# A change to a kernel

A Trainium2 kernel in raw Bass. Each change is traced through the code before it is run; then its result is given, and at the end why.

## The inputs

From the reference program:

~~~python
D_MODEL = 1024
BATCH = 1
SEQ = 256
DEPTH = 1
N_HEADS_DIL = 6
N_HEADS_MOBA = 6
N_HEADS_MEM = 4
N_HEADS_MIX = N_HEADS_DIL + N_HEADS_MOBA + N_HEADS_MEM
HEAD_DIM = D_MODEL // N_HEADS_MIX
W_DIL = N_HEADS_DIL * HEAD_DIM
W_MOBA = N_HEADS_MOBA * HEAD_DIM
W_MEM = N_HEADS_MEM * HEAD_DIM
MIX_WIDTH = W_DIL + W_MOBA + W_MEM
IN_WIDTH = 3 * W_DIL + 3 * W_MOBA + W_MEM
DIL_CONFIGS = ((128, 1), (512, 4), (2048, 16))
BAND_BLOCK = 128
MOBA_BLOCK = 256
MOBA_TOPK = 3
MOBA_QBLOCK = 128
MEM_LEN = 256
PEER_HEADS = 8
PEER_NKEYS = 128
PEER_EXPERTS = PEER_NKEYS * PEER_NKEYS
PEER_TOPK = 16
PEER_DKEY = 256
PEER_CHUNK = 128
RMS_EPS = 1e-6
NEG_INF = -1e30
DEPTH_2 = 2
CHUNK = 64
Q_BLOCK = 128
EPS = 1e-6
HEAD_DIM_2 = 64
FOX_HEADS = 8
FOX_W = FOX_HEADS * HEAD_DIM_2
SB_HEADS = 8
SB_W = SB_HEADS * HEAD_DIM_2
MLA_HEADS = 8
MLA_Q_RANK = 384
MLA_KV_RANK = 256
MLA_NOPE = 64
MLA_ROPE = 32
MLA_V = 64
MLA_W = MLA_HEADS * MLA_V
ROPE_BASE = 10000.0
N_BRANCH = 3
def setup_inputs(seed=0):
    out = dict(first_inputs(seed))
    for name, value in second_inputs(seed + 1).items():
        if name != "x":
            out[name + "_2"] = value
    return out
def setup_inputs(seed=0):
    import zlib
    import numpy as np
    out = dict(_drawn_inputs(seed))
    spreads = {}
    factors = {'qg_dil': 4.753,
     'kg_dil': 4.646,
     'qg_moba': 3.911,
     'kg_moba': 4.167,
     'qg_mem': 4.331,
     'kg_mem': 3.908,
     'g_memtok': 3.229,
     'og_dil': 3.725,
     'og_moba': 3.534,
     'og_mem': 4.26,
     'g_ffn': 2.944,
     'g_mix_2': 2.832,
     'b_ada_2': 5.403,
     'g_mla_q_2': 8.0,
     'w_mla_uq_2': 2.874,
     'g_mla_kv_2': 8.0}
    for name, (base, spread) in spreads.items():
        noise = np.random.default_rng([zlib.crc32(name.encode()), seed]).standard_normal(out[name].shape)
        drawn = base * np.exp(spread * noise) if base else spread * noise
        out[name] = jnp.asarray(drawn.astype(out[name].dtype))
    for name, factor in factors.items():
        out[name] = (out[name] * factor).astype(out[name].dtype)
    return out
~~~

## The kernel

This version passes the check below. Parts that the changes do not touch are left out, as marked.

~~~python
import math
from contextlib import ExitStack
import numpy as np
import concourse.bass as bass
from concourse import mybir
F32 = mybir.dt.float32
F32R = mybir.dt.float32r
U32 = mybir.dt.uint32
I32 = mybir.dt.int32
ALU = mybir.AluOpType
ACT = mybir.ActivationFunctionType
AX_X = mybir.AxisListType.X
P = 128
D = 1024
DC = D // P
S = 256
# ... lines 17 to 21 left out
NLAYER = 2
FT = 22
NKEY = 128
LOWEST = -3.0e38
RING = 6
# ... lines 27 to 30 left out
AHEAD = 72
KEPT = 40
ADA_LAST = 24
S_QK = 0
# ... lines 35 to 37 left out
S_VM = S_MEM_V + MEM_V
S_OUT1 = S_VM + W_IN_V // 2
S_PQ = S_OUT1 + W_OUT1
S_PEER = S_PQ + PEER_Q
# ... lines 42 to 48 left out
PEER_HALVES = PQ_HALVES + 2 * PEER_SLOTS
L_QL, L_KVL, L_F, L_KR, L_FQK, L_FV, L_SQK, L_SV, L_UQ, L_UK, L_UV, L_GATE, L_WO, L_OUT, L_FFN, L_SLOTS = (
    int(x) for x in np.cumsum([0, 3, 2, 1, 2, 8, 4, 8, 4, 4, 2, 2, 24, 12, 8, 3 * FT]))
# ... lines 52 to 58 stand in the diff
R_V, R_MEM_K = W_IN_QK, W_IN_QK + W_IN_V
FIRST_ROWS = [r + j for r, n in ((0, W_IN_QK), (R_MEM_K, MEM_K), (R_V, 4), (R_MEM_K + MEM_K, MEM_V), (R_V + 4, 4))
              for j in range(n)]
assert len(FIRST_ROWS) == S_OUT1
T_QK, T_MEM, T_V, T_MEM_V, T_VM, T_PQ, T_KEYS, T_LAYER = (
# ... lines 64 to 77 left out
assert L_TILES % 2 == 0
PLAIN_BANK = (3, 5)
W_MIX, W_FFN, L_WIDE = 0, 1, 2
# ... lines 81 to 86 stand in the diff
def nth_product(jj):
    return sum(br != 0 for br, _ in WO_TURN[:jj])
def evicted_before(t):
    if any(t - first in (0, 1) for first in AFTER_TOKENS):
        return t - 3
    return t - 1
HEADS1, HEADS2, SBH = 16, 16, 8
FOX, BREAK, LATENT = range(3)
UNITS = [(r // 2, 2 * k + r % 2) for k in range(4) for r in range(6)]
NUNIT = len(UNITS)
def nth_soft(u):
    return sum(br != BREAK for br, _ in UNITS[:u])
def nth_break(u):
    return sum(br == BREAK for br, _ in UNITS[:u])
# ... lines 101 to 105 left out
PAIR_CHUNK = (0, 1, 2, 6, 7, 3, 4, 5)
# ... lines 107 to 153 left out
V_GMIX, V_GMEM, V_GQK, V_OG, V_GFFN, V_C, V_GFIN, V_B2, V_LAYER = (
# ... lines 155 to 157 left out
VN = V_LAYER + NLAYER * VL_COLS
def build(nc, stream, consts, early, vecs, x_in, mem_in, keys_in, pos_in, cond_in, sel_in, ada_in, out):
    with ExitStack() as ctx:
        def sb(name, shape, dt=F32):
            return ctx.enter_context(nc.sbuf_tensor(name, shape, dt))
        def sem(name):
            return ctx.enter_context(nc.semaphore(name))
        ring = sb("ring", [P, RING, 1024])
        xT_at = nc.sbuf_base
        xT = sb("xT", [P, DC, S])
        uT_at = nc.sbuf_base
        uT = sb("uT", [P, DC, S])
        cst = sb("cst", [P, C_KEEP])
        vec = sb("vec", [P, VN])
# ... lines 172 to 189 left out
        root, rstd = roots[:, 0, :], roots[:, 1, :]
# ... lines 191 to 223 left out
        oT = cut(8, S)
# ... lines 225 to 227 left out
        x_scaled, p_scaled = oT, qk[:, 0:DC, :]
# ... lines 229 to 320 left out
        bank = [ctx.enter_context(nc.psum_tensor(f"bank{i}", [P, 512], F32)) for i in range(8)]
# ... lines 322 to 326 left out
        slot_begun = sem("slot_begun")
# ... lines 328 to 341 left out
        x_normed = sem("input_normed_chunk_ready")
# ... lines 343 to 347 left out
        og_sq = sem("head_pair_squared")
        og_sum = sem("group_square_sums_ready")
        og_root = sem("group_root_ready")
        og_chunk = sem("group_normed_chunk_ready")
# ... lines 352 to 358 left out
        tile_full = sem("tile_full")
        tile_out = sem("tile_evicted")
        score_full = sem("score_full")
        score_read = sem("score_read")
# ... lines 363 to 369 left out
        mix_full = sem("mix_full")
# ... lines 371 to 425 left out
        wide_root = sem("wide_root_ready")
# ... lines 427 to 447 left out
        silu_done = sem("silu_done")
        up_full = sem("ffn_up_full")
# ... lines 450 to 455 stand in the diff
            return parts[:, h % 4, :].rearrange("p (c m) -> p c m", c=4)[:, :, 0:8]
        def forget_weights(h):
# ... lines 458 to 463 left out
        def pair_chunk(u):
            br, h = UNITS[u]
            return {FOX: 0, LATENT: 4, BREAK: 8}[br] + h // 2
# ... lines 467 to 475 left out
        def _(sp):
            for k in range(4):
                sp.dma_start(xT[:, 2 * k:2 * k + 2, :], x_in[:, 2 * k:2 * k + 2, :]).then_inc(x_loaded[k], 16)
            for s in range(2):
                sp.dma_start(ring[:, s, :], stream[s]).then_inc(loaded[s], 16)
            sp.dma_start(memT, mem_in).then_inc(mem_loaded, 16)
            for s in range(2, RING):
                sp.dma_start(ring[:, s, :], stream[s]).then_inc(loaded[s], 16)
            sp.dma_start(erl, early).then_inc(early_loaded, 16)
            sp.dma_start(cst[:, 512:C_KEEP], consts[:, 512:C_KEEP]).then_inc(cst_loaded, 16)
            sp.dma_start(cond[:, :], cond_in).then_inc(cond_loaded, 16)
            sp.dma_start(pos_i[:, :], pos_in).then_inc(pos_loaded, 16)
            nfirst = (S_PEER // RING) - 1
            for n in range(RING, 5 * RING):
                sp.wait_ge(slot_begun, n + 2 - RING)
                row = FIRST_ROWS[n] if n < S_OUT1 else n
                sp.dma_start(ring[:, n % RING, :], stream[row]).then_inc(loaded[n % RING], 16)
            with sp.Fori(5, 1 + nfirst) as it:
                for s in range(RING):
                    sp.wait_ge(slot_begun, it * RING + (s + 2 - RING))
                    sp.dma_start(ring[:, s, :], stream[it * RING + s]).then_inc(loaded[s], 16)
            sp.wait_ge(mix_taken, M_OUT1)
            sp.dma_start(keysT, keys_in).then_inc(keys_loaded, 16)
            sp.dma_start(x_kept, xT[:, :, :]).then_inc(inputs_put, 16)
            sp.wait_ge(cond_ready, 1)
            sp.dma_start(cond_kept, cond[:, :]).then_inc(inputs_put, 16)
            def refill(it, s, row):
                sp.wait_ge(slot_begun, it * RING + (s + 2 - RING))
                sp.dma_start(ring[:, s, :], stream[row]).then_inc(loaded[s], 16)
# ... lines 505 to 512 left out
            def put_act(i):
                sp.wait_ge(gelu_done, i + 2)
                sp.dma_start(acts_kept[:, i - KEPT, :], act2[:, i % 2, :]).then_inc(act_put[i % 2], 16)
            def acts_return(g):
                rows = slice(g * BACK, (g + 1) * BACK)
                for side in range(2):
                    sp.wait_ge(act_put[side], (AHEAD - KEPT) // 2 * 16)
                sp.wait_ge(w_ready, (g + 1) * BACK)
                sp.dma_start(G[:, rows, :], acts_kept[:, rows, :]).then_inc(acts_back[g], 16)
            first, put, last = S_PEER // RING, (S_PEER + KEPT + 6) // RING, (S_PEER + 2 * AHEAD) // RING
# ... lines 523 to 527 left out
            for n in range(put * RING, last * RING):
# ... lines 529 to 532 left out
                if k == AHEAD + 8:
                    sp.wait_ge(pg_full, S // 4)
                    sp.dma_start(cond[:, :], cond_kept).then_inc(inputs_back, 16)
                    sp.dma_start(xT[:, :, :], x_kept).then_inc(inputs_back, 16)
                if k >= AHEAD + 14 and (k - AHEAD - 14) % BACK == 0 and (k - AHEAD - 14) // BACK < len(acts_back):
                    acts_return((k - AHEAD - 14) // BACK)
            for s in range(RING):
                refill(last, s, row_of(last * RING + s))
            with sp.Fori(last + 1, S_LAYER // RING) as it:
                for s in range(RING):
                    refill(it, s, it * RING + s)
            with sp.Fori(0, NLAYER) as l:
                for n in range(L_SLOTS):
                    sp.wait_ge(slot_begun, l * L_SLOTS + (S_LAYER + n + 2 - RING))
# ... lines 547 to 553 stand in the diff
        def _(pe):
            def slot(n, uses=0):
                pe.wait_ge(loaded[n % RING], (uses + (n // RING + 1)) * 16)
                return ring[:, n % RING, :]
# ... lines 558 to 561 left out
            def linear(n, t, src, kc, uses=0, width=P, fresh=None, begun=1):
                w = slot(n, uses)
                b = free_bank(t)
                for c in range(kc):
                    if fresh is not None:
                        pe.wait_ge(fresh[0], fresh[1] + (c + 1))
                    m = pe.matmul(b[0:width, 0:S], w[:, c * width:(c + 1) * width], src[:, c, :],
                                  start=c == 0, stop=c == kc - 1)
                    if c == 0:
                        m.then_inc(slot_begun, begun)
                m.then_inc(tile_full, 1)
                return m
            def tokens_major(n, b0, src, kc, per, width, uses=0):
                for c in range(kc):
                    if c % per == 0:
                        w = slot(n + c // per, uses)
                    for tt in range(2):
# ... lines 579 to 581 left out
                        if c % per == 0 and tt == 0:
                            m.then_inc(slot_begun, 1)
                m.then_inc(tile_full, 2)
# ... lines 585 to 605 left out
            def passes(h, before, outs, u, l, fresh=None, width=P, unread=0, ended=1):
                pe.wait_ge(lo_ready, before + (h + 1))
                for c in range(4):
# ... lines 609 to 611 left out
                    o, first, last = outs(cc)
                    if fresh is not None:
                        pe.wait_ge(fresh[0], fresh[1] + (cc + 1))
                    m = pe.matmul(o, hi, u(cc), start=first, stop=False)
                    if c == 0 and h % 2 == 0:
                        m.then_inc(slot_begun, 1)
                    if c == 0 and h % 2 and unread:
                        m.then_inc(slot_begun, unread)
# ... lines 620 to 630 left out
            def scaled_chunk(n, c, j, src, stage):
                pe.wait_ge(times_gain, stage * DC + (c + 1))
                m = pe.matmul(bank[j][:, 0:S], ring[:, (n + j) % RING, c * P:(c + 1) * P], src[:, c, :],
                              start=c == 0, stop=c == DC - 1)
                return m
            pe.wait_ge(bias_ready, 1)
            for _ in range(10):
                pe.matmul(bank[3][:, 0:P], wgt2[:, 0, 0:P], wgt2[:, 0, 0:P], start=True, stop=True)
            pe.wait_ge(ones_loaded, 16)
            for c in range(DC):
# ... lines 641 to 661 stand in the diff
                        m = passes(h, 0, lambda c: (b[:, 0:S], c == 0, c == DC - 1),
                                   lambda c: u_hi[:, c, :], lambda c: x_lo[:, c, :],
                                   (nlo_chunk, 0) if j == QK_PLAIN else None)
                    m.then_inc(tile_full, 1)
                else:
                    linear(S_QK + j, T_QK + j, memT, DC)
# ... lines 668 to 672 left out
            def scores(a):
                qt, kt, _, full, _, h = heads1[a]
                if a >= 2:
                    pe.wait_ge(score_read, a - 1)
# ... lines 677 to 705 left out
            begun = {kind: 0 for kind in pieces}
            def project_values(kind):
# ... lines 708 to 710 left out
                if kind != "mem":
                    if k == 0:
                        pe.wait_ge(tile_out, t)
                    for c in (2 * k, 2 * k + 1):
# ... lines 715 to 717 left out
                        for tt in range(2):
                            o, rows = bank[tt][:, 0:width], slice(tt * P, (tt + 1) * P)
                            m = pe.matmul(o, u_hi[:, c, rows], hi, start=c == 0, stop=False)
                            if tt == 0 and c % 2 == 0:
                                m.then_inc(slot_begun, 1)
# ... lines 723 to 726 left out
                    if c == DC - 1:
                        m.then_inc(tile_full, 2)
# ... lines 729 to 732 left out
                for c in range(k * per, (k + 1) * per):
                    for tt in range(2):
# ... lines 735 to 737 left out
                        if c % per == 0 and tt == 0:
                            m.then_inc(slot_begun, 1)
                if c == DC - 1:
                    m.then_inc(tile_full, 2)
            def group_sum(o, pairs):
                for p in pairs:
# ... lines 744 to 749 stand in the diff
                    pe.wait_ge(pnorm_ready, 8)
                if a < 16:
                    scores(a)
                if a == 0:
                    pair_sum(7)
                for kind in FILL.get(a, ()):
                    project_values(kind)
# ... lines 757 to 780 stand in the diff
                if c == DC - 1:
# ... lines 782 to 790 stand in the diff
            for j in range(4):
                mix_part(j, PAIR_CHUNK[5:8], False, True)
            for j in range(4, 8):
                mix_part(j, PAIR_CHUNK, True, True)
# ... lines 795 to 798 left out
            slot(S_PQ)
            slot(S_PQ + 1)
            for j in range(PQ_PLAIN):
                for c in range(DC):
                    m = scaled_chunk(S_PQ, c, j, p_scaled, 1)
                    if c == 0:
                        m.then_inc(slot_begun, 1)
# ... lines 806 to 810 left out
                m.then_inc(tile_full, 1)
            for j in range(PQ_PLAIN, PEER_Q):
# ... lines 813 to 817 left out
                m.then_inc(tile_full, 1)
            pe.wait_ge(keys_loaded, 16)
            pe.wait_ge(tile_out, T_KEYS)
            for j in range(8):
# ... lines 822 to 827 left out
                m.then_inc(tile_full, 1)
# ... lines 829 to 836 left out
            def sum_half(h, before, wi, first, tokens=(0, 1)):
# ... lines 838 to 840 left out
                for tt in tokens:
# ... lines 842 to 846 left out
                    if tt == 0 and h % 2 == 0:
                        m.then_inc(slot_begun, 1)
# ... lines 849 to 867 left out
            def expert_sum(i, k, turns, experts=6, slots=12):
                first = i == 0 and isinstance(turns, int)
# ... lines 870 to 928 left out
            for l in range(NLAYER):
# ... lines 930 to 1045 left out
                soft0, break0, unit0 = l * HEADS2, l * SBH, l * NUNIT
# ... lines 1047 to 1052 left out
                def unit_scores(u):
                    br, h = UNITS[u]
                    pe.wait_ge(score_read, unit0 + (HEADS1 + max(0, u - 1)))
# ... lines 1056 to 1072 left out
                def unit_turn(u):
                    o = bank[4 + u % 2]
                    if u < 2:
                        pe.wait_ge(pt_copied, soft0 + HEADS1)
                    elif UNITS[u - 2][0] == BREAK:
                        pe.wait_ge(ex_ready, break0 + (nth_break(u - 2) + 1))
                    else:
                        pe.wait_ge(pt_copied, soft0 + (HEADS1 + nth_soft(u - 2) + 1))
# ... lines 1081 to 1089 left out
                    pe.wait_ge(prob_ready, soft0 + (HEADS1 + a + 1))
# ... lines 1091 to 1093 left out
                def unit_values(u):
                    br, h = UNITS[u]
# ... lines 1096 to 1099 left out
                    else:
                        a = nth_soft(u)
                        pe.wait_ge(pt_copied, soft0 + (HEADS1 + a + 1))
                        v, pt, done = f_v if br == FOX else m_v, pt_sb[:, a % 2, :], pv_full
                    if u % 2 == 0:
                        pe.wait_ge(out_taken, l * (NUNIT // 2) + (8 + max(0, u // 2 - 1)))
# ... lines 1106 to 1110 left out
                def branch_out(jj):
                    y = WO_TURN[jj][0] * 4
                    passes(LH_WO + jj, before,
                           lambda c: (bank[wo_bank(jj)][:, 0:S], c % 4 == 0, c % 4 == 3),
                           lambda c: y_hi[:, y + c % 4, :], lambda c: y_lo[:, y + c % 4, :]).then_inc(mix_full, 1)
                def branch_out_ahead(jj):
                    pe.wait_ge(tile_out, tiles + (T_LAYER + LT_GATE + NUNIT - 1 + jj))
                    pe.wait_ge(out_taken, l * (NUNIT // 2) + (8 + LAST_FOX // 2 + 1))
                    branch_out(jj)
                for s in range(NUNIT + 3):
                    if s < NUNIT:
                        unit_scores(s)
                        gate_logits(s)
                    if 0 <= s - 2 < NUNIT:
                        unit_turn(s - 2)
                    for u in (s - 4, s - 3):
                        if 0 <= u < NUNIT and u + steps_to_values(u) == s:
                            unit_values(u)
                    if s == NUNIT:
# ... lines 1130 to 1139 stand in the diff
                def out_halves(j, halves, fresh=None):
                    for h in halves:
                        m = passes(LH_OUT + 2 * j + h, before,
                                   lambda c: (bank[out_bank(j)][:, 0:S], c == 0, c == DC - 1),
                                   lambda c: m_hi[:, c, :], lambda c: m_lo[:, c, :], fresh)
                    return m
                def out_chunks(j, chunks, begun=0):
                    for c in chunks:
# ... lines 1148 to 1153 left out
                        if c == 0:
                            m.then_inc(slot_begun, 1)
                        m = pe.matmul(o, hi, m_lo[:, c, :], start=False, stop=False)
                        if c == chunks[0] and begun:
                            m.then_inc(half_begun, begun)
# ... lines 1159 to 1165 left out
                out_chunks(0, range(6, 8)).then_inc(mix_full, 1)
                out_chunks(1, range(6, 8), 2).then_inc(mix_full, 1)
                for j in range(2, 8):
                    pe.wait_ge(mix_taken, mixed + (M_OUT1 + 24 + j - 3))
                    out_halves(j, (0, 1)).then_inc(mix_full, 1)
# ... lines 1171 to 1178 left out
                def ffn_up(f, k, more, before, fresh=None):
                    if f >= 2:
                        pe.wait_ge(silu_done, more + (f - 1))
                    ffn_in(k, 2 * (f % 2), before, fresh).then_inc(g_full, 1)
# ... lines 1183 to 1195 left out
                pe.wait_ge(wide_root, l * L_WIDE + 2)
# ... lines 1197 to 1204 left out
            for c in range(DC):
                pe.wait_ge(sq_chunk, NLAYER * L_WIDE * DC + (c + 1))
# ... lines 1207 to 1209 left out
        def _(act):
            def evict(t, dst, more=0, func=ACT.Copy, scale=1.0, bias=0.0, width=S, rows=P, at=None):
                act.wait_ge(tile_full, more + (t + 1))
                src = bank[t % 2 if at is None else at][0:rows, 0:width]
                return act.activation(dst, src, func, scale=scale, bias=bias).then_inc(tile_out, 1)
            def square(dst, src, scale=D ** -0.5):
                return act.activation(dst, src, ACT.Square, scale=scale)
            def inverse_root_of(dst, log, src, scale=1.0):
                act.activation(log, src, ACT.Ln, scale=scale, bias=small[:, 0:1])
                act.drain()
                return act.activation(dst, log, ACT.Exp, scale=-0.5)
# ... lines 1221 to 1231 left out
            act.dma_start(vec[:, :], vecs).then_inc(vec_loaded, 16)
            act.preload_act_table_set("natural_log_exp_and_others")
            for c in range(DC):
                if c % 2 == 0:
                    act.wait_ge(x_loaded[c // 2], 16)
                square(sq[:, c, :], xT[:, c, :]).then_inc(x_sq, 1)
            act.wait_ge(bias_ready, 1)
            act.wait_ge(x_sum, 1)
            inverse_root_of(rstd[:, 0:S], root[:, 0:S], bank[2][:, 0:S]).then_inc(x_root, 1)
# ... lines 1241 to 1245 left out
            for c in range(DC):
                act.wait_ge(x_normed, c + 1)
                act.activation(u_hi[:, c, :], uT[:, c, :], ACT.Copy).then_inc(nhi_chunk, 1)
            def pair_root(p):
# ... lines 1250 to 1253 left out
                inverse_root_of(r, r, bank[6 + p % 2][:, :], 1.0 / HD).then_inc(proot_ready, 1)
            for j in range(1, W_IN_QK + MEM_K):
# ... lines 1256 to 1258 left out
                if j == 2:
                    act.wait_ge(tile_out, T_QK + 2)
# ... lines 1261 to 1264 left out
                if j == QK_PLAIN:
                    act.wait_ge(mem_sum, 1)
                    inverse_root_of(wgt2[:, 1, :], wgt2[:, 0, :], bank[2][:, 0:S]).then_inc(mem_root, 1)
# ... lines 1268 to 1287 left out
            def copy(a):
# ... lines 1289 to 1292 left out
                act.activation(pt_sb[:, a % 2, 0:w], bank[4][:, 0:w], ACT.Copy).then_inc(pt_copied, 1)
            def square_pair(p):
                act.wait_ge(out_taken, p + 1)
                square(og_sqs[:, p, :], oT[:, PAIR_CHUNK[p], :], 1.0).then_inc(og_sq, 1)
            for a in range(16 + 2):
# ... lines 1298 to 1303 left out
                for h in VALUE_HALVES.get(a, ()):
                    value_high(h, h == DC + 3)
                if a >= 2:
# ... lines 1307 to 1316 stand in the diff
            inverse_root_of(wgt2[:, 1, :], wgt2[:, 0, :], bank[4][:, 0:S], 1.0 / 384).then_inc(og_root, 1)
            for c in range(DC):
                act.wait_ge(mix_taken, c + 1)
                square(sq[:, c, :], xT[:, c, :]).then_inc(p_sq, 1)
                act.activation(p_scaled[:, c, :], xT[:, c, :], ACT.Copy, scale=vec[:, V_GFFN + c:V_GFFN + c + 1])\
# ... lines 1322 to 1331 left out
            inverse_root_of(token_inv[:, :], token_root[:, :], bank[3][:, S:S + 2]).then_inc(inv_ready, 1)
            query_high(1)
            for c in range(DC):
                act.wait_ge(p_normed, c + 1)
                act.activation(u_hi[:, c, :], memT[:, c, :], ACT.Copy).then_inc(nhi_chunk, 1)
# ... lines 1337 to 1374 left out
            def last_columns(n):
                last = hot_j[n % 4][:, 2:4, :].rearrange("p a b -> p (a b)")
                act.activation(last, last, ACT.Relu, scale=-1.0, bias=1.0).then_inc(col_last, 1)
# ... lines 1378 to 1381 left out
            for i in range(KEPT // 6 * 6 - 6, KEPT):
# ... lines 1383 to 1388 left out
                if i == TURN_AT:
# ... lines 1390 to 1392 left out
                    act.activation(pickT[:, 2, :], bank[3][:, 0:S], ACT.Copy).then_inc(turn_out, 1)
# ... lines 1394 to 1475 left out
            for l in range(NLAYER):
# ... lines 1477 to 1491 left out
                done, step, at, last = (y_bank, y_step, 0, NKEY) if l == 0 else (d_bank, d_step, 3 * (l - 1), l * FT)
# ... lines 1493 to 1575 left out
                def unit_exps(u):
# ... lines 1577 to 1585 left out
                    act.wait_ge(max_ready, soft0 + (HEADS1 + a + 1))
                    act.wait_ge(pt_full, soft0 + (HEADS1 + max(0, a - 2)))
# ... lines 1588 to 1592 left out
                def unit_copy(u):
# ... lines 1594 to 1596 left out
                    act.wait_ge(pt_full, soft0 + (HEADS1 + a + 1))
                    act.wait_ge(pv_full, soft0 + (HEADS1 + max(0, a - 1)))
                    act.activation(pt_sb[:, a % 2, 0:384], bank[4 + u % 2][:, 0:384], ACT.Copy).then_inc(pt_copied, 1)
                def pair_high(u):
                    if UNITS[u][0] == BREAK:
                        act.wait_ge(sbpv_full, break0 + (nth_break(u) + 1))
                    else:
                        act.wait_ge(pv_full, soft0 + (HEADS1 + nth_soft(u) + 1))
# ... lines 1605 to 1633 left out
                def gate_pair(k):
                    br, j = WO_TURN[2 * k]
                    g = gates[:, 8 * br + j:8 * br + j + 2, :].rearrange("p a b -> p (a b)")
                    act.activation(g, g, ACT.Sigmoid).then_inc(gate_ready, 1)
                def merged_high(c):
                    act.wait_ge(merged_ready, l * DC + (c + 1))
                    act.activation(m_hi[:, c, :], merged[:, c, :], ACT.Copy).then_inc(mhi_chunk, 1)
# ... lines 1641 to 1644 left out
                gate_pair(1)
                gate_pair(2)
                for h in range(5, 24):
# ... lines 1648 to 1656 stand in the diff
                weight_high(LH_OUT + 2)
                merged_high(6)
                merged_high(7)
                weight_high(LH_OUT + 3)
                def high_input(c):
                    act.wait_ge(x_chunk, wide + (DC + c + 1))
                    act.activation(f_hi[:, c, 0:S], xT[:, c, :], ACT.Identity, scale=small[:, 48 + c:49 + c])\
# ... lines 1664 to 1700 left out
            act.preload_act_table_set("natural_log_exp_and_others")
            keep_sums(0, d_bank, 3 * (NLAYER - 1) + 1)
            keep_sums(1, d_bank, 3 * (NLAYER - 1) + 3)
# ... lines 1704 to 1709 stand in the diff
            def low_half(n, h, before):
                pool.wait_ge(hi_ready, before + (h + 1))
                pool.tensor_tensor(part_lo[:, h % 4, :], ring[:, n % RING, (h % 2) * 512:(h % 2 + 1) * 512],
# ... lines 1713 to 1746 left out
            def late_modulations():
                used = NLAYER * ADA - ADA_EARLY - ADA_LAST + 1
                pool.wait_ge(mix_full, M_OUT1 + L_MIX)
# ... lines 1750 to 1756 left out
            for l in range(NLAYER):
                pool.wait_ge(x_chunk, l * (L_WIDE * DC) + 1)
                pool.memset(fq[HD:HD + 1, :, :], 1.0).then_inc(rows_set, 1)
                if l == 0:
                    for n in range(4):
                        pool.dma_start(ada_first[:, n, :], ada_in[NLAYER * ADA - ADA_LAST + n])\
                            .then_inc(first_loaded[n], 16)
                for c in range(1, DC - 1):
                    pool.wait_ge(sq_chunk, l * (L_WIDE * DC) + (DC + c + 1))
                    m = pool.tensor_tensor(sq[:, 0, :], sq[:, 0, :], sq[:, c, :], ALU.add)
                    if c < DC - 2:
                        pool.drain()
# ... lines 1769 to 1774 stand in the diff
                return v.scalar_tensor_tensor(dst, src, gain, r, ALU.mult, ALU.mult).then_inc(done, 1)
            inv_rows = bank[2][:, S:2 * S]
            v.memset(wgt2[:, 0, 0:P], 0.0)
# ... lines 1778 to 1780 left out
            for c in range(DC):
                if c % 2 == 0:
                    v.wait_ge(x_loaded[c // 2], 16)
                v.tensor_scalar(x_scaled[:, c, :], xT[:, c, :], vec[:, V_GMIX + c:V_GMIX + c + 1], None, ALU.mult)\
                    .then_inc(times_gain, 1)
            for lo, n in ((0, 3), (6, 3), (12, 2)):
                g = vec[:, V_GQK + lo:V_GQK + lo + n]
# ... lines 1788 to 1801 left out
            def pair_squares_of_heads(p):
                v.wait_ge(tile_out, T_QK + 2 * p + 2)
                pair = qk[:, 2 * p:2 * p + 2, :].rearrange("p a b -> p (a b)")
                v.tensor_tensor(pairsq[:, p, :], pair, pair, ALU.mult).then_inc(psq_ready, 1)
# ... lines 1806 to 1815 left out
            for j in range(2):
                v.wait_ge(tile_full, T_QK + j + 1)
                v.tensor_tensor(qk[:, j, :], bank[j][:, 0:S], rstd[:, 0:S], ALU.mult).then_inc(tile_out, 1)
            v.drain()
            pair_squares_of_heads(0)
            for c in range(DC):
                v.wait_ge(nhi_chunk, c + 1)
                v.tensor_tensor(x_lo[:, c, :], uT[:, c, :], u_hi[:, c, :], ALU.subtract).then_inc(nlo_chunk, 1)
# ... lines 1824 to 1859 left out
            def top(a):
# ... lines 1861 to 1874 left out
                m.then_inc(score_read, 1)
# ... lines 1876 to 1892 left out
            def take(p):
                v.wait_ge(pv_full, 2 * p + 2)
                v.tensor_copy(oT[:, PAIR_CHUNK[p], :], bank[6 + p % 2][:, 0:S]).then_inc(out_taken, 1)
            def take_group(g):
                r, pairs = ((rstd[:, 0:S], (0, 1, 2)), (rstd[:, S:2 * S], (3, 4)), (wgt2[:, 1, :], (5, 6, 7)))[g]
                v.wait_ge(og_root, g + 1)
                for p in pairs:
                    c = PAIR_CHUNK[p]
                    normed(oT[:, c, :], oT[:, c, :], vec[:, V_OG + c:V_OG + c + 1], r, og_chunk)
            for a in range(16 + 4):
# ... lines 1903 to 1907 left out
                    value_low(h)
                if a >= 5 and a % 2:
# ... lines 1910 to 1916 stand in the diff
            v.wait_ge(pos_loaded, 16)
            ang, kf, t1 = tab[:, 2, :], tab[:, 3, :], tab[:, 4, :]
# ... lines 1919 to 1944 left out
            for j in range(M_OUT1):
                v.wait_ge(mix_full, j + 1)
                v.tensor_tensor(xT[:, j, :], bank[j][:, 0:S], xT[:, j, :], ALU.add).then_inc(mix_taken, 1)
# ... lines 1948 to 1957 left out
            def scale_query(j):
                v.wait_ge(tile_full, T_PQ + j + 1)
                v.tensor_tensor(qry[:, j, :], bank[j][:, 0:S], rstd[:, 0:S], ALU.mult).then_inc(tile_out, 1)
# ... lines 1961 to 2182 left out
            for l in range(NLAYER):
# ... lines 2184 to 2280 left out
                soft0, break0, unit0 = l * HEADS2, l * SBH, l * NUNIT
                def unit_top(u):
                    v.wait_ge(score_full, unit0 + (HEADS1 + u + 1))
                    br, h = UNITS[u]
# ... lines 2285 to 2295 left out
                    v.wait_ge(exp_done, soft0 + (HEADS1 + max(0, a - 2)))
# ... lines 2297 to 2302 left out
                    m.then_inc(score_read, 1)
# ... lines 2304 to 2306 left out
                def unit_mid(u):
# ... lines 2308 to 2320 left out
                    v.wait_ge(exp_done, soft0 + (HEADS1 + a + 1))
# ... lines 2322 to 2335 left out
                def take_pair(u):
                    br, h = UNITS[u]
                    if br == BREAK:
                        v.wait_ge(sbpv_full, break0 + (nth_break(u) + 1))
                    else:
                        v.wait_ge(pv_full, soft0 + (HEADS1 + nth_soft(u) + 1))
                    at = pair_chunk(u)
                    v.wait_ge(yhi_ready, l * (NUNIT // 2) + (u // 2 + 1))
# ... lines 2344 to 2348 left out
                for s in range(NUNIT + 5):
# ... lines 2350 to 2355 left out
                    for u in (s - 5, s - 4):
                        if 0 <= u < NUNIT and u % 2 and u + steps_to_values(u) + 1 == s:
                            take_pair(u)
                    if 0 <= s - 1 < NUNIT:
                        unit_mid(s - 1)
                    if s <= NUNIT:
                        weight_low(LH_GATE + 2 * s + (3 if s < NUNIT else 2))
                mixed = l * L_MIX
                def merged_low(c):
                    v.wait_ge(mhi_chunk, l * DC + (c + 1))
                    v.tensor_tensor(m_lo[:, c, :], merged[:, c, :], m_hi[:, c, :], ALU.subtract)\
                        .then_inc(mlo_chunk, 1)
                weight_low(LH_WO + 3)
                for jj in range(24):
# ... lines 2370 to 2377 stand in the diff
                    dst = merged[:, j, :] if br == 0 else prod[:, jj % 2, :]
                    v.tensor_tensor(dst, bank[wo_bank(jj)][:, 0:S], gates[:, 8 * br + j, :], ALU.mult).then_inc(mix_taken, 1)
                    if br:
                        v.drain()
                        m = v.tensor_tensor(merged[:, j, :], merged[:, j, :], prod[:, jj % 2, :], ALU.add)
                        if br == 1:
                            m.then_inc(merged_ready, 1)
                weight_low(LH_OUT + 2)
                merged_low(DC - 2)
                merged_low(DC - 1)
                weight_low(LH_OUT + 3)
                def add_out(j):
                    v.wait_ge(mix_full, mixed + (M_OUT1 + 24 + j + 1))
# ... lines 2391 to 2412 left out
                v.wait_ge(wide_root, l * L_WIDE + 2)
                weight_low(LH_FFN + 5)
                def scale_gate(f, more):
# ... lines 2416 to 2418 left out
                    v.tensor_tensor(act2[:, f % 2, :], b[:, 0:S], rstd[:, 0:S], ALU.mult).then_inc(gate_scaled, 1)
# ... lines 2420 to 2466 left out
                if l == 0:
                    vl, n = V_LAYER + (NLAYER - 1) * VL_COLS, ADA - ADA_LAST
                    v.tensor_tensor(mod[:, NLAYER - 1, n:ADA], mod[:, NLAYER - 1, n:ADA],
                                    vec[:, vl + VL_BADA + n:vl + VL_BADA + ADA], ALU.add)
                    v.drain()
                    v.scalar_tensor_tensor(gmod[:, NLAYER - 1, 8:16], mod[:, NLAYER - 1, 32:40], 1.0,
                                           vec[:, vl + VL_GFFN:vl + VL_GFFN + 8], ALU.add, ALU.mult)
                    v.drain()
                if l < NLAYER - 1:
                    gains(l + 1)
                for c in range(DC):
                    if c % 2 == 0:
                        v.wait_ge(sums_turned, (l + 1) * 4 + (c // 2 + 1))
                    v.scalar_tensor_tensor(xT[:, c, :], bank[TURNED[c // 2]][:, (c % 2) * S:(c % 2 + 1) * S],
# ... lines 2481 to 2487 stand in the diff
    k, m = w.shape
    return w.reshape(k // P, P, m).transpose(1, 0, 2).reshape(P, -1)
def weight_stream(i):
# ... lines 2491 to 2498 left out
    def chunks(w, per):
# ... lines 2500 to 2607 left out
~~~

## The check

Each version is built for the chip and then run in the instruction-level simulator with its race detector on. The run must end, and the outputs must be finite and agree with the reference within bounds. A version can fail by a data race, a semaphore race, a deadlock, NaN or inf, wrong values, a read of memory that it has not written, or a refusal by the build. The simulator fills memory that was never written with NaN and refuses most reads of bytes that still belong to an earlier tile. The race detector takes semaphore waits and drains, with what follows from them, as order. Queue order serves between TensorE's matmuls and transposes, except in the row-tile case below; on another engine it does not order a compute instruction's write after an earlier compute instruction's read, whatever the distance. It also counts as data races, when nothing orders them, two engines on one PSUM bank and 32-partition quadrant, reads included; two matmuls from different row tiles of one tiling mode into one bank and quadrant; and two Pool instructions in which different Q7 cores both read or both write the same 16 partitions, the cores being counted from each operand's start partition. A wait on an engine's compute instruction covers its earlier compute instructions. Most reads of SBUF or PSUM bytes last written under another tensor's name are refused, padding included.

## Change 1, to the kernel above

~~~diff
--- before.py
+++ after.py
@@ -52,7 +52,9 @@
 R_F, R_FQK, R_FV, R_KR, R_QL, R_KVL, R_SQK = (int(x) for x in np.cumsum([0, 1, 8, 4, 2, 3, 2]))
 LAYER_ROWS = [r + j for r, n in ((R_QL, 3), (R_KVL, 2), (R_F, 1), (R_KR, 2), (R_FQK, 8), (R_FV, 4),
                                  (R_SQK, L_SLOTS - R_SQK)) for j in range(n)]
-WO_TURN = [(br, 2 * pair + j) for pair in range(4) for br in (0, 2, 1) for j in range(2)]
+WO_TURN = [(br, 2 * pair + j) for br, pair in ((0, 0), (2, 0), (0, 1), (1, 0), (2, 1), (1, 1)) for j in range(2)]
+WO_TURN += [(br, 2 * pair + j) for pair in (2, 3) for br in (0, 2, 1) for j in range(2)]
+WO_EARLY = 6
 LAYER_ROWS[L_WO:L_WO + 12] = [L_WO + br * 4 + j // 2 for br, j in WO_TURN[::2]]
 NSLOT = S_LAYER + NLAYER * L_SLOTS
 assert S_LAYER % RING == 0 and L_SLOTS % RING == 0
@@ -81,6 +83,8 @@
 BANK_FV, BANK_SV, BANK_UV = 4, 6, 4
 AFTER_TOKENS = (LT_SQK, LT_UQ, LT_GATE)
 def wo_bank(jj):
+    if jj == WO_EARLY - 1:
+        return 3
     return jj if jj < 2 else 4 + (jj - 2) % 4
 def out_bank(j):
     return wo_bank(24 + j)
@@ -450,6 +454,8 @@
         h_ready = sem("ffn_hidden_ready")
         d_step = sem("ffn_down_step")
         fin_ready = sem("final_ready")
+        fin_pool = sem("final_last_chunks_ready_by_gpsimd")
+        fin_gained = sem("final_last_chunks_times_gain")
         stored = sem("stored")
         block = ctx.enter_context(nc.Block())
         def forget_columns(parts, h):
@@ -547,7 +553,10 @@
                     sp.dma_start(ring[:, n % RING, :], stream[l * L_SLOTS + (S_LAYER + LAYER_ROWS[n])])\
                         .then_inc(loaded[n % RING], 16)
             for pair in range(4):
-                sp.wait_ge(fin_ready, pair * 2 + 2)
+                if pair < 3:
+                    sp.wait_ge(fin_ready, pair * 2 + 2)
+                else:
+                    sp.wait_ge(fin_pool, 1)
                 sp.dma_start(out[:, pair * 2:pair * 2 + 2, :], uT[:, pair * 2:pair * 2 + 2, :]).then_inc(stored, 16)
             sp.wait_ge(stored, 64)
         @block.tensor
@@ -641,21 +650,18 @@
                 pe.wait_ge(x_sq, c + 1)
                 m = sum_squares(bank[2][:, 0:S], c, c == 0, c == DC - 1)
             m.then_inc(x_sum, 1)
-            slot(S_QK)
-            slot(S_QK + 1)
-            for c in range(DC):
-                m = scaled_chunk(S_QK, c, 0, x_scaled, 0)
-                if c == 0:
-                    m.then_inc(slot_begun, 1)
-                if c == DC - 1:
-                    m.then_inc(tile_full, 1)
-                m = scaled_chunk(S_QK, c, 1, x_scaled, 0)
-            m.then_inc(tile_full, 1)
+            for j in range(2):
+                slot(S_QK + j)
+                for c in range(DC):
+                    m = scaled_chunk(S_QK, c, j, x_scaled, 0)
+                    if c == 0:
+                        m.then_inc(slot_begun, 1)
+                m.then_inc(tile_full, 1)
             for j in range(2, W_IN_QK + MEM_K):
                 if j == W_IN_QK:
                     pe.wait_ge(mem_normed, 1)
                 if j < QK_PLAIN:
-                    linear(S_QK + j, T_QK + j, uT, DC, fresh=(x_normed, 0) if j == 2 else None, begun=2 if j == 2 else 1)
+                    linear(S_QK + j, T_QK + j, uT, DC, fresh=(x_normed, 0) if j == 2 else None)
                 elif j < W_IN_QK:
                     b = free_bank(T_QK + j)
                     for h in (2 * (j - QK_PLAIN), 2 * (j - QK_PLAIN) + 1):
@@ -744,6 +750,17 @@
                     pe.wait_ge(og_sq, p + 1)
                     m = pe.matmul(o, ONES, og_sqs[:, p, :], start=p == pairs[0], stop=p == pairs[-1])
                 m.then_inc(og_sum, 1)
+            def mix_part(j, chunks, first, last):
+                w = slot(S_OUT1 + j)
+                for i, c in enumerate(chunks):
+                    if j == 0:
+                        pe.wait_ge(og_chunk, PAIR_CHUNK.index(c) + 1)
+                    m = pe.matmul(bank[j][:, 0:S], w[:, c * P:(c + 1) * P], oT[:, c, :],
+                                  start=first and i == 0, stop=last and i == len(chunks) - 1)
+                    if i == 0 and last:
+                        m.then_inc(slot_begun, 1)
+                if last:
+                    m.then_inc(mix_full, 1)
             pe.wait_ge(pnorm_ready, 3)
             for a in range(16 + 3):
                 if a == 6:
@@ -757,24 +774,17 @@
                 if a == 12:
                     group_sum(bank[5][:, 0:S], (0, 1, 2))
                 if a == 15:
-                    group_sum(bank[5][:, S:2 * S], (3, 4))
+                    group_sum(bank[1][:, 0:S], (3, 4))
                 if 0 <= a - 2 < 16:
                     turn(a - 2)
                 if 0 <= a - 3:
                     if a - 3 in (0, 6, 10):
                         pe.wait_ge(tile_out, {0: T_V, 6: T_MEM_V, 10: T_VM}[a - 3] + 2)
                     values(a - 3)
-            def mix_part(j, chunks, first, last):
-                w = slot(S_OUT1 + j)
-                for i, c in enumerate(chunks):
-                    if j == 0:
-                        pe.wait_ge(og_chunk, PAIR_CHUNK.index(c) + 1)
-                    m = pe.matmul(bank[j][:, 0:S], w[:, c * P:(c + 1) * P], oT[:, c, :],
-                                  start=first and i == 0, stop=last and i == len(chunks) - 1)
-                    if i == 0 and last:
-                        m.then_inc(slot_begun, 1)
-                if last:
-                    m.then_inc(mix_full, 1)
+                if a == 18:
+                    pe.wait_ge(og_root, 2)
+                if a >= 17:
+                    mix_part(a - 17, PAIR_CHUNK[0:3], True, False)
             def mixed_sum(c):
                 pe.wait_ge(p_sq, c + 1)
                 m = token_sums(bank[3][:, S:2 * S], c, c == 0, c == DC - 1)
@@ -782,9 +792,9 @@
                     m.then_inc(p_sum, 1)
             pe.wait_ge(tile_out, T_PQ)
             pe.wait_ge(score_read, 16)
-            for j in range(4):
+            for j in range(2, 4):
                 mix_part(j, PAIR_CHUNK[0:3], True, False)
-                if j == 1:
+                if j == 2:
                     group_sum(bank[4][:, 0:S], (5, 6, 7))
             for j in range(4):
                 mix_part(j, PAIR_CHUNK[3:5], False, False)
@@ -1130,10 +1140,11 @@
                         branch_out_ahead(0)
                 branch_out_ahead(1)
                 pe.wait_ge(out_taken, l * (NUNIT // 2) + (8 + LAST_BREAK // 2 + 1))
-                branch_out(2)
-                branch_out(3)
+                pe.wait_ge(score_read, unit0 + (HEADS1 + NUNIT))
+                for jj in range(2, WO_EARLY):
+                    branch_out(jj)
                 pe.wait_ge(out_taken, l * (NUNIT // 2) + (8 + NUNIT // 2))
-                for jj in range(4, 24):
+                for jj in range(WO_EARLY, 24):
                     if jj >= 6:
                         pe.wait_ge(mix_taken, mixed + (M_OUT1 + jj - 3))
                     branch_out(jj)
@@ -1307,10 +1318,12 @@
                     copy(a - 2)
                 if a >= 6 and a % 2 == 0:
                     square_pair((a - 6) // 2)
+                if a == 14:
+                    act.wait_ge(og_sum, 1)
+                    inverse_root_of(rstd[:, 0:S], root[:, 0:S], bank[5][:, 0:S], 1.0 / 384).then_inc(og_root, 1)
                 if a == 16:
                     act.wait_ge(og_sum, 2)
-                    inverse_root_of(rstd[:, 0:S], root[:, 0:S], bank[5][:, 0:S], 1.0 / 384).then_inc(og_root, 1)
-                    inverse_root_of(rstd[:, S:2 * S], root[:, S:2 * S], bank[5][:, S:2 * S], 1.0 / 256).then_inc(og_root, 1)
+                    inverse_root_of(rstd[:, S:2 * S], root[:, S:2 * S], bank[1][:, 0:S], 1.0 / 256).then_inc(og_root, 1)
             square_pair(6)
             square_pair(7)
             act.wait_ge(og_sum, 3)
@@ -1648,9 +1661,9 @@
                     weight_high(LH_WO + h)
                     if h % 2 and h <= 21:
                         gate_pair((h + 1) // 2)
-                    if h in (9, 15, 21):
-                        merged_high((h - 9) // 3)
-                        merged_high((h - 9) // 3 + 1)
+                    if h in (11, 15, 21):
+                        for c in {11: (0, 1), 15: (2, 3), 21: (4, 5)}[h]:
+                            merged_high(c)
                 act.preload_act_table_set("natural_log_exp_and_others")
                 weight_high(LH_OUT)
                 weight_high(LH_OUT + 1)
@@ -1704,6 +1717,9 @@
             keep_sums(3, d_step, NLAYER * FT)
             for c in range(DC):
                 square_chunk(c, NLAYER * L_WIDE * DC)
+            for c in range(DC - 2, DC):
+                m = act.activation(uT[:, c, :], xT[:, c, :], ACT.Copy, scale=vec[:, V_GFIN + c:V_GFIN + c + 1])
+            m.then_inc(fin_gained, 1)
             take_wide_root(NLAYER * L_WIDE + 1)
         @block.gpsimd
         def _(pool):
@@ -1769,6 +1785,11 @@
                 m.then_inc(sq_added, 1)
                 if l == 0:
                     late_modulations()
+            pool.wait_ge(fin_gained, 1)
+            pool.wait_ge(wide_root, NLAYER * L_WIDE + 1)
+            for c in range(DC - 2, DC):
+                m = pool.tensor_tensor(uT[:, c, :], uT[:, c, :], rstd[:, 0:S], ALU.mult)
+            m.then_inc(fin_pool, 1)
         @block.vector
         def _(v):
             def normed(dst, src, gain, r, done):
@@ -1910,7 +1931,7 @@
                     take((a - 5) // 2)
                 if 2 <= a < 10:
                     modulation_early(a - 2)
-                if a == 17:
+                if a == 16:
                     take_group(0)
             take_group(1)
             take_group(2)
@@ -2370,8 +2391,8 @@
                     br, j = WO_TURN[jj]
                     if jj >= 2:
                         weight_low(LH_WO + jj + 2)
-                    if jj >= 8 and jj % 6 in (2, 3):
-                        merged_low((jj - 8) // 6 * 2 + jj % 2)
+                    if jj in (10, 11, 14, 15, 20, 21):
+                        merged_low({10: 0, 14: 2, 20: 4}[jj - jj % 2] + jj % 2)
                     v.wait_ge(mix_full, mixed + (M_OUT1 + jj + 1))
                     if jj % 2 == 0:
                         v.wait_ge(gate_ready, l * 12 + (jj // 2 + 1))
@@ -2481,7 +2502,7 @@
                                            vec[:, 40 + c:41 + c], xT[:, c, :], ALU.mult, ALU.add).then_inc(x_chunk, 1)
                 v.drain()
             v.wait_ge(wide_root, NLAYER * L_WIDE + 1)
-            for c in range(DC):
+            for c in range(DC - 2):
                 v.scalar_tensor_tensor(uT[:, c, :], xT[:, c, :], vec[:, V_GFIN + c:V_GFIN + c + 1], rstd[:, 0:S],
                                        ALU.mult, ALU.mult).then_inc(fin_ready, 1)
 def feature_tile(w):
~~~

### Trace

1. Hunks in order.
- `WO_TURN` is reordered and `WO_EARLY = 6` is new. `LAYER_ROWS` follows.
- `wo_bank(5)` becomes 3 (it was 7).
- Semaphores `fin_pool` and `fin_gained` are added.
- SP stores output pair 3 after `fin_pool`.
- PE: tiles 0 and 1 are no longer interleaved, and `begun=2` is gone.
- PE: `mix_part` is defined earlier. The (3, 4) group sum goes to bank 1. `mix_part(0)` and `(1)` run at a=17 and 18, leaving j=2, 3 for the later loop.
- PE: `branch_out(2..5)` run before the full `out_taken` wait.
- ACT: first group root at a=14, second at a=16 from bank 1. `merged_high` moves to h=11, 15, 21. ACT writes `uT` chunks 6, 7.
- Pool multiplies those chunks by `rstd`.
- DVE: `take_group(0)` at a=16, `merged_low` at jj 10, 11, 14, 15, 20, 21, final loop over six chunks.

2. `WO_TURN` by hand: jj 0,1 = br0 j0,1; 2,3 = br2 j0,1; 4,5 = br0 j2,3; 6,7 = br1 j0,1; 8,9 = br2 j2,3; 10,11 = br1 j2,3. Then 12-17 and 18-23 keep the pattern 0,2,1. Each (br, j) occurs once, br0 first and br1 last for each j. `WO_TURN[::2]` gives 12 rows, and jj, jj+1 share a row. The stream matches.

3. Does `merged_ready` still count chunks in order? br1 comes at 6,7,10,11,16,17,22,23 with j=0..7, so count c+1 means chunk c.

4. Is `prod[:, jj % 2]` overwritten before its add has read it? jj=2 adds from slot 0, then jj=3 drains. jj=6 writes slot 0 later still, and jj=8 follows the drain of jj=7. `merged[2]`, written at jj=4, is read at jj=8 after several drains. No unordered pair on DVE.

5. Do the moved splits deadlock? ACT at h=11 has issued halves through 11, then needs `merged_ready` 2, set at DVE jj=7. DVE has by then asked only for `weight_low(LH_WO + 9)`. DVE jj=10 asks for half 12, which ACT issues after `merged_high(0)` and `(1)`; `merged_low(0)` then finds its count. At h=15 ACT needs count 4, from jj=11, which needs half 13. PE's pass 11 needs `mix_taken` for jj 0..7 only. DVE jj=14 needs half 16, after `merged_high(2)` and `(3)`. h=21 needs count 6 from jj=17; jj=20 needs half 22, next on ACT. The low order 0,1,2,3,4,5 then 6,7 equals the high order. No cycle.

6. Gates: jj=4 waits for `gate_ready` 3, from `gate_pair(2)`, issued before the h loop. jj=6 needs `gate_pair(3)`, at h=5. `gate_pair` and DVE both index by `WO_TURN`.

7. Are `y` inputs ready for jj 2..5? `y = br * 4`, and `pair_chunk` places FOX at 0, LATENT at 4, BREAK at 8. br2 is thus BREAK and br0 FOX. Waiting for `LAST_BREAK // 2 + 1` covers both, since the last FOX pair (9) precedes pair 10. LATENT is first read at jj=6, after `8 + NUNIT // 2`.

8. Banks for jj 2..5 are 4, 5, 6, 3. The attention pair banks follow 6 + pair parity in the printed first stage; the layer's own lines are left out. With that parity bank 6 holds pair 10, already taken, and bank 7 holds pair 11, not written early. Bank 3 is a score bank; the new wait `score_read >= unit0 + (HEADS1 + NUNIT)` covers every score of the layer. jj=6 (bank 4) waits for three taken tiles, jj=0..2. jj=9 (bank 7) waits after all pairs. `out_bank` uses indices from 24, unchanged.

9. Can PE stall on `lo_ready` before the last pair is taken? Half 4 is made at DVE jj=2, after the unit loop. Unit 23's values are issued by PE before these passes, so DVE gets there.

10. Tiles 0 and 1: `slot_begun` now reads 1, 2, 3 as slots 0, 1, 2 begin. SP's load n=6 waits for 2, which slot 1's first matmul gives. By the Trainium skill's TensorE page matmuls start and complete in program order, so slot 0 has been read. The dropped `begun=2` is compensated by the +1 at j=1. DVE reads bank 0 while PE fills bank 1.

11. Bank 1 at a=15: `project_values` writes banks 0 and 1. PE waited at a=13 (`a - 3 == 10`) for `tile_out >= T_VM + 2`, the last value tiles. Both banks are evicted.

12. Bank 5 at a=14: ACT reads it after `og_sum` 1, while PE's second sum now goes to bank 1, so no collision. PE's later `mix_part(5)` follows `og_chunk`, hence `og_root` 1.

13. Bank 1 at a=18: ACT reads it after `og_sum` 2, and PE waits `og_root` 2 before `mix_part(1)`. Bank 0 is idle at a=17.

14. Cycle at a=17? PE needs `og_chunk` 3, from DVE a=16, which needs `og_root` 1 from ACT a=14, which needs PE a=12. PE's `turn(15)` and `values(14)` precede `mix_part(0)`. ACT a=16 needs PE a=15. The (3, 4) sum needs `og_sq` 5, ACT a=14, from DVE's take at a=13. All point backwards. `take_group(0)` overwrites `oT` chunks that ACT squared before `og_root` 1.

15. Weight slots: load `S_OUT1 + 3` needs `slot_begun` `S_OUT1 - 1`, reached before a=17. Partial `mix_part` calls give no increment; the `last` calls give one each. `start` is true once per bank for j 0..3. The (5,6,7) sum in bank 4 waits for `og_sq` 8, behind ACT's last copy of bank 4.

16. Final chunks: `square_chunk(7)` should wait for chunk 7's `x_chunk`; its body is left out. ACT writes `uT[6:8]` by Copy with a per-partition scale, legal on ScalarE. Pool waits for `fin_gained` and the same `wide_root` count as DVE, reads `uT` and `rstd` in SBUF, and `fin_pool` covers both writes. DVE gives `fin_ready` 6; SP waits for 2, 4, 6, then `fin_pool`; `stored` reaches 64.

17. Does ACT write `uT` too early over an overlay? Its write now precedes `wide_root`, but the last `x_chunk` follows `sums_turned`, so the FFN's PE reads are over. Only `sq` would still be in use by PE; its placement is left out, and no printed line puts it inside `uT`.

18. Weighing: no fault is established. The riskiest new access is PE's bank 3 write at jj=5, closed by `pe.wait_ge(score_read, unit0 + (HEADS1 + NUNIT))`; next is ACT's early `uT` write, whose overlays are partly unseen. The forecast is a pass.

Verdict before the run: it passes the check (chance of passing: 80 in 100).

### Result

The version passed the check. It also gave the right result on a Trainium2 chip.

## Why change 1 passed

A near version failed with a data race:

~~~text
PsumBankConflict: PSUM bank conflict (core 0): Activation READ(bank5) and the earlier PE WRITE(bank5) both use PSUM bank 5, partitions 0-31, and nothing orders them: the earlier instruction is PE instruction #530 and engine Activation is only synchronized with PE instructions through #525.
Prior Instruction I-2569 :  PE Matmult wait:S[head_pair_squared]>=4 out=[dt.float32@bank5_set+256:[[512, 128], [1, 256]]] in=[dt.float32@arena_set+16384:[[32768, 128], [1, 256]], dt.float32@cst_set:[[2194, 128], [1, 128]]] start_tensor_calc=True stop_tensor_calc=False tile_size=(128, 128) tile_position=(0, 0) 
[cut]
~~~

From that version to this one:

~~~diff
--- before.py
+++ after.py
@@ -775,5 +775,5 @@
                     group_sum(bank[5][:, 0:S], (0, 1, 2))
                 if a == 15:
-                    group_sum(bank[5][:, S:2 * S], (3, 4))
+                    group_sum(bank[1][:, 0:S], (3, 4))
                 if 0 <= a - 2 < 16:
                     turn(a - 2)
@@ -782,4 +782,6 @@
                         pe.wait_ge(tile_out, {0: T_V, 6: T_MEM_V, 10: T_VM}[a - 3] + 2)
                     values(a - 3)
+                if a == 18:
+                    pe.wait_ge(og_root, 2)
                 if a >= 17:
                     mix_part(a - 17, PAIR_CHUNK[0:3], True, False)
@@ -1322,5 +1324,5 @@
                 if a == 16:
                     act.wait_ge(og_sum, 2)
-                    inverse_root_of(rstd[:, S:2 * S], root[:, S:2 * S], bank[5][:, S:2 * S], 1.0 / 256).then_inc(og_root, 1)
+                    inverse_root_of(rstd[:, S:2 * S], root[:, S:2 * S], bank[1][:, 0:S], 1.0 / 256).then_inc(og_root, 1)
             square_pair(6)
             square_pair(7)
~~~

The easiest place to break is the early root of group 0. At a=14 ACT waits only for `og_sum` 1 and reads `bank[5][:, 0:S]`, while PE goes on to the (3, 4) sum at a=15.

In the near version that sum went to `bank[5][:, S:2 * S]`. The message names the pair: an Activation READ of bank 5 and PE matmul I-2569, writing at `bank5_set+256` after `head_pair_squared` >= 4, which is p=3. ACT was synchronized only through PE #525, and the write is #530. `og_sum` 1 covers the first sum alone. Different columns do not help: the rule, from the PSUM page and the message, is one engine at a time per bank and 32-partition quadrant. In the kernel before the change both roots stood behind `act.wait_ge(og_sum, 2)`, so both sums were finished.

Here `group_sum(bank[1][:, 0:S], (3, 4))` moves the second sum away. ACT reads bank 1 after `og_sum` 2. The next PE write there is `mix_part(1)` at a=18, and `pe.wait_ge(og_root, 2)` puts it behind that read. Bank 1 with that wait missing was not run. Earlier, `T_VM + 2` on `tile_out`, waited for at a=13, frees bank 1 of value tiles. Bank 5 is next written by `mix_part(5)`, behind `og_chunk` and so `og_root` 1.

The trace in hindsight. The forecast was right. Step 12 decided it: bank 5 is left to ACT after the first sum. One step is false in its ground. Step 15 says that the (5, 6, 7) sum in bank 4 waits for `og_sq` 8, behind ACT's last copy of bank 4. `group_sum` waits for `p + 1` before each matmul, so its first write, for p=5, waits only for `og_sq` 6. ACT gives that at a=16, one turn before its last copy of bank 4, `copy(15)` at a=17. The order against that copy must come from another wait, probably one on `pt_copied` in `values(15)` at a=18, whose body is not printed. The run settles for the simulator the early `uT` write of step 17 and the bank 3 write of step 8; the chip run gave right results as well. Step 8 took the layer's pair banks from the first stage, step 11 took the `T_VM` tiles as the last without `FILL` printed, and steps 16 and 17 rested on the unprinted `square_chunk` body and `sq` placement. The closing step ranked bank 3 as the riskiest access; the near run shows the break at bank 5, which step 12 had closed.

To carry over. When a read of one half of a PSUM bank is moved ahead of a producer's second write, check that the second write goes to another bank or is ordered with the read, since disjoint columns still collide. Then check the new bank's next writer against the moved read.
